# A change to a kernel

A Trainium2 kernel in Tile. Each change is traced through the code before it is run; then its result is given, and at the end why.

## The inputs

From the reference program:

~~~python
D_MODEL = 2048
BATCH = 1
SEQ = 256
DEPTH = 2
ML_HEADS = 4
ML_DIM = D_MODEL // 16
ML_WIDTH = ML_HEADS * ML_DIM
ML_CONV = 3
FORGET_BIAS_LO = 3.0
FORGET_BIAS_HI = 6.0
NEG_INIT = -1e30
RET_HEADS = 4
RET_QK = D_MODEL // 32
RET_V = D_MODEL // 16
RET_WIDTH = RET_HEADS * RET_V
RET_DECAY_BASE = 5.0
MLA_HEADS = 8
MLA_NOPE = D_MODEL // 16
ROPE_DIM = D_MODEL // 32
MLA_V = D_MODEL // 16
MLA_Q_RANK = D_MODEL // 4
MLA_KV_RANK = D_MODEL // 8
MLA_WIDTH = MLA_HEADS * MLA_V
MIX_WIDTH = ML_WIDTH + RET_WIDTH + MLA_WIDTH
IN_SIZES = (ML_WIDTH, ML_WIDTH, ML_WIDTH, ML_WIDTH, 4 * ML_HEADS,
            RET_HEADS * RET_QK, RET_HEADS * RET_QK, RET_WIDTH, RET_WIDTH,
            MLA_Q_RANK, MLA_KV_RANK, ROPE_DIM)
IN_WIDTH = sum(IN_SIZES)
D_FF = 4 * D_MODEL
CHUNK = 128
Q_BLOCK = 128
ROPE_THETA = 10000.0
EPS = 1e-6
kernel_name = 'hybrid_mlstm_retention_mla_encoder'
_drawn_inputs = setup_inputs
def setup_inputs(seed: int = 0) -> dict:
    key = jax.random.key(seed)
    ks = jax.random.split(key, 20)
    def nrm(k, shape, scale):
        return jax.random.normal(k, shape, jnp.float32) * scale
    def gain(k, shape):
        return 1.0 + 0.02 * jax.random.normal(k, shape, jnp.float32)
    x = nrm(ks[0], (BATCH, SEQ, D_MODEL), 1.0)
    positions = (jax.random.randint(ks[1], (BATCH, 1), 0, 1024, dtype=jnp.int32)
                 + jnp.arange(SEQ, dtype=jnp.int32)[None, :]).astype(jnp.int32)
    forget = jnp.linspace(FORGET_BIAS_LO, FORGET_BIAS_HI, ML_HEADS, dtype=jnp.float32)
    zeros = jnp.zeros((ML_HEADS,), jnp.float32)
    b_gates = jnp.concatenate([zeros, forget, zeros, forget])[None, :] + nrm(ks[2], (DEPTH, 4 * ML_HEADS), 0.1)
    return {
        'x': x,
        'positions': positions,
        'g_mix': gain(ks[3], (DEPTH, D_MODEL)),
        'w_in': nrm(ks[4], (DEPTH, D_MODEL, IN_WIDTH), D_MODEL ** -0.5),
        'b_gates': b_gates,
        'w_conv': nrm(ks[5], (DEPTH, ML_CONV, 2 * ML_WIDTH), ML_CONV ** -0.5),
        'g_ml_out': gain(ks[6], (DEPTH, ML_WIDTH)),
        'g_ret_out': gain(ks[7], (DEPTH, RET_WIDTH)),
        'g_q_norm': gain(ks[8], (DEPTH, MLA_Q_RANK)),
        'w_q_up': nrm(ks[9], (DEPTH, MLA_Q_RANK, MLA_HEADS * (MLA_NOPE + ROPE_DIM)), MLA_Q_RANK ** -0.5),
        'g_kv_norm': gain(ks[10], (DEPTH, MLA_KV_RANK)),
        'w_kv_up': nrm(ks[11], (DEPTH, MLA_KV_RANK, MLA_HEADS * (MLA_NOPE + MLA_V)), MLA_KV_RANK ** -0.5),
        'w_out': nrm(ks[12], (DEPTH, MIX_WIDTH, D_MODEL), MIX_WIDTH ** -0.5),
        'g_ffn': gain(ks[13], (DEPTH, D_MODEL)),
        'w_ff1': nrm(ks[14], (DEPTH, D_MODEL, D_FF), D_MODEL ** -0.5),
        'w_ff2': nrm(ks[15], (DEPTH, D_FF, D_MODEL), D_FF ** -0.5),
        'g_final': gain(ks[16], (D_MODEL,)),
    }
def setup_inputs(seed=0):
    import zlib
    import numpy as np
    out = dict(_drawn_inputs(seed))
    spreads = {}
    factors = {'g_mix': 2.853,
     'g_ml_out': 32.978,
     'g_ret_out': 7.621,
     'g_q_norm': 8.0,
     'g_kv_norm': 8.0,
     'g_final': 24.76,
     'g_ffn': 4.563}
    for name, (base, spread) in spreads.items():
        noise = np.random.default_rng([zlib.crc32(name.encode()), seed]).standard_normal(out[name].shape)
        drawn = base * np.exp(spread * noise) if base else spread * noise
        out[name] = jnp.asarray(drawn.astype(out[name].dtype))
    for name, factor in factors.items():
        out[name] = (out[name] * factor).astype(out[name].dtype)
    return out
~~~

## The kernel

This version passes the check below. Parts that the changes do not touch are left out, as marked.

~~~python
import math
from contextlib import ExitStack
import numpy as np
import concourse.bass as bass
import concourse.tile as tile
from concourse import mybir
from concourse._compat import with_exitstack
F32 = mybir.dt.float32
F32R = mybir.dt.float32r
I32 = mybir.dt.int32
AF = mybir.ActivationFunctionType
ALU = mybir.AluOpType
AX = mybir.AxisListType
PSUM = bass.MemoryType.PSUM
P = 128
S = 256
D = 2048
DEPTH = 2
KT = D // P
IN_W = 4432
FF = 4 * D
NGRP = 8
CH = 1024
EPS = 1e-6
NEG = -1e30
ML_SCALE = 128 ** -0.5
MLA_SCALE = 192 ** -0.5
NRAW = 4
NHL = 4
C_MASK = 0
C_DEC = 256
C_SC = 768
C_FREQ = 784
C_W = 816
G_MIX, G_FFN, G_ML, G_RET, G_Q, G_KV, W_CONV, B_GATE, PAR_W = 0, 16, 32, 36, 40, 44, 46, 70, 86
def weight_plan():
    plan = []
    def nat(key, l, mat, kts, c0, w):
        per = max(1, CH // w)
        if not plan:
            kts0, kts = kts[:2], kts[2:]
            chunks = [([k], c0, w) for k in kts0]
        else:
            chunks = []
        chunks += [(kts[i:i + per], c0, w) for i in range(0, len(kts), per)]
        plan.append((key, l, mat, chunks))
    def stat(key, l, mat, kts, tiles):
        per = CH // P
        pairs = [(t, k) for t in tiles for k in kts]
        chunks = [pairs[i:i + per] for i in range(0, len(pairs), per)]
        plan.append((key, l, mat, chunks))
    k16 = list(range(16))
    kout = [8, 9, 10, 11, 12, 13, 14, 15, 0, 1, 2, 3, 4, 5, 6, 7]
    for l in range(DEPTH):
        nat("c_q", l, "w_in", k16, 1024, 512)
        nat("c_kv", l, "w_in", k16, 1536, 336)
        nat("r_qk", l, "w_in", k16, 1872, 512)
        for h in range(0, 8, 4):
            stat(("kn", h), l, "w_kv_up", [0, 1], [h, h + 1, h + 2, h + 3])
        for b in range(2):
            nat(("v", b), l, "w_kv_up", [0, 1], 1024 + 512 * b, 512)
        for h in range(0, 8, 2):
            stat(("qn", h), l, "w_q_up", [0, 1, 2, 3], [h, h + 1])
        nat("qr", l, "w_q_up", [0, 1, 2, 3], 1024, 512)
        nat("r_v", l, "w_in", k16, 2896, 512)
        stat("ml_q", l, "w_in", k16, [0, 1, 2, 3])
        stat("ml_k", l, "w_in", k16, [4, 5, 6, 7])
        nat("ml_v", l, "w_in", k16, 2384, 512)
        nat("ml_o", l, "w_in", k16, 3408, 512)
        nat("r_g", l, "w_in", k16, 3920, 512)
        for part, kk in (("a", kout[:8]), ("b", kout[8:])):
            for b in range(2):
                nat(("out" + part, b), l, "w_out", kk, 512 * b, 512)
        for b in range(2, 4):
            nat(("out", b), l, "w_out", kout, 512 * b, 512)
        def ff1(g, i):
            f = g * 8 + 2 * i
            if g == 0 and i == 0:
                for half in range(2):
                    for t in range(2):
                        stat(("ff1", f + t, half), l, "w_ff1", k16[8 * half:8 * half + 8], [f + t])
            else:
                stat(("ff1", f), l, "w_ff1", k16, [f, f + 1])
        def ff2(g, b):
            nat(("ff2", g, b), l, "w_ff2", [g * 8 + i for i in range(8)], 512 * b, 512)
        for i in range(4):
            ff1(0, i)
        for g in range(NGRP):
            for i in range(4):
                if g + 1 < NGRP:
                    ff1(g + 1, i)
                ff2(g, i)
    return plan
def chunk_width(chunk):
    if isinstance(chunk, tuple):
        return len(chunk[0]) * chunk[2]
    return len(chunk) * P
def in_columns():
    r = np.arange
    return np.concatenate([
        r(0, 1024), r(3600, 4112), r(4112, 4432), r(2048, 2064), r(2064, 2576),
        r(1024, 1536), r(2576, 3088), r(1536, 2048), r(3088, 3600)])
def q_up_columns():
    c = np.arange(1536).reshape(8, 192)
    return np.concatenate([c[:, :128].reshape(-1), c[:, 128:].reshape(-1)])
def kv_up_columns():
    c = np.arange(2048).reshape(8, 256)
    return np.concatenate([c[:, :128].reshape(-1), c[:, 128:].reshape(-1)])
def lay_out_weights(inputs):
    mats = {}
    for l in range(DEPTH):
        mats["w_in", l] = np.asarray(inputs["w_in"])[l][:, in_columns()]
        mats["w_q_up", l] = np.asarray(inputs["w_q_up"])[l][:, q_up_columns()]
        mats["w_kv_up", l] = np.asarray(inputs["w_kv_up"])[l][:, kv_up_columns()]
        for n in ("w_out", "w_ff1", "w_ff2"):
            mats[n, l] = np.asarray(inputs[n])[l]
    plan = weight_plan()
    total = sum(P * chunk_width(c) for _, _, _, cs in plan for c in cs)
    flat = np.empty(total, np.float32)
    off = 0
    for _, l, mat, chunks in plan:
        m = mats[mat, l].reshape(-1, P, mats[mat, l].shape[1])
        for c in chunks:
            w = chunk_width(c)
            dst = flat[off:off + P * w].reshape(P, w)
            if isinstance(c, tuple):
                kts, c0, cw = c
                for i, k in enumerate(kts):
                    dst[:, i * cw:(i + 1) * cw] = m[k][:, c0:c0 + cw]
            else:
                for i, (t, k) in enumerate(c):
                    dst[:, i * P:(i + 1) * P] = m[k][:, t * P:(t + 1) * P]
            off += P * w
    return flat
def constants():
    c = np.zeros((P, C_W), np.float64)
    s = np.arange(P)[:, None]
    l = np.arange(P)[None, :]
    fwd = np.where(s <= l, 0.0, NEG)
    bwd = np.where(s >= l, 0.0, NEG)
    c[:, C_MASK:C_MASK + 256] = np.concatenate([fwd, bwd], axis=1)
    gam = np.float32(1.0) - np.exp2(np.float32(-5.0) - np.arange(4, dtype=np.float32))
    lg = np.log(gam.astype(np.float64)).astype(np.float32).astype(np.float64)
    lr = lg[::-1]
    i = np.arange(P, dtype=np.float64)
    for h in range(4):
        dec = (np.where(s <= l, np.exp(np.where(s <= l, l - s, 0) * lg[h]), 0.0)
               + np.where(s >= l, np.exp(np.where(s >= l, s - l, 0) * lr[h]), 0.0))
        c[:, C_DEC + h * P:C_DEC + (h + 1) * P] = dec * 0.125
        c[:, C_SC + h] = np.exp((128 - i) * lr[h])
        c[:, C_SC + 4 + h] = np.exp((127 - i) * lg[h]) * 0.125
        c[:, C_SC + 8 + h] = np.exp((i + 1) * lg[h])
        c[:, C_SC + 12 + h] = np.exp(i * lr[h]) * 0.125
    c[:, C_FREQ:C_FREQ + 32] = (10000.0 ** (-np.arange(32) / 32.0))[None, :]
    return c.astype(np.float32)
def lay_out_params(inputs):
    out = np.empty((P, P + DEPTH * PAR_W), np.float32)
    out[:, :P] = np.eye(P, dtype=np.float32)
    for l in range(DEPTH):
        def cols(name):
            return np.asarray(inputs[name])[l].reshape(-1, P).T
        o = out[:, P + l * PAR_W:P + (l + 1) * PAR_W]
        o[:, G_MIX:G_MIX + 16] = cols("g_mix")
        o[:, G_FFN:G_FFN + 16] = cols("g_ffn")
        o[:, G_ML:G_ML + 4] = cols("g_ml_out")
        o[:, G_RET:G_RET + 4] = cols("g_ret_out")
        o[:, G_Q:G_Q + 4] = cols("g_q_norm")
        o[:, G_KV:G_KV + 2] = cols("g_kv_norm")
        wc = np.asarray(inputs["w_conv"])[l].reshape(3, 8, P)
        o[:, W_CONV:W_CONV + 24] = wc.transpose(2, 1, 0).reshape(P, 24)
        o[:, B_GATE:B_GATE + 16] = np.asarray(inputs["b_gates"])[l][None, :]
    return out
class Stream:
    def __init__(self, nc, pool, w, plan):
        self.nc, self.pool, self.w = nc, pool, w
        self.sizes = [chunk_width(c) for _, _, _, cs in plan for c in cs]
        self.offs = np.concatenate([[0], np.cumsum([P * s for s in self.sizes])]).tolist()
        self.raw, self.parts = {}, {}
        self.nload = self.nprep = 0
    def load(self, upto):
        while self.nload < min(upto, len(self.sizes)):
            i = self.nload
            f = self.sizes[i]
            t = self.pool.tile([P, CH], F32, name=f"wraw{i}", tag="wraw", bufs=NRAW)
            self.nc.sync.dma_start(
                out=t[:, :f], in_=self.w[self.offs[i]:self.offs[i + 1]].rearrange("(p f) -> p f", p=P))
            self.raw[i] = t
            self.nload += 1
    def prep(self, upto):
        while self.nprep < min(upto, len(self.sizes)):
            i = self.nprep
            f = self.sizes[i]
            self.load(i + 1)
            raw = self.raw.pop(i)
            hi = self.pool.tile([P, CH], F32R, name=f"whi{i}", tag="whi", bufs=NHL)
            lo = self.pool.tile([P, CH], F32R, name=f"wlo{i}", tag="wlo", bufs=NHL)
            self.nc.scalar.activation(hi[:, :f], raw[:, :f], AF.Copy)
            self.nc.vector.tensor_tensor(lo[:, :f], raw[:, :f], hi[:, :f].bitcast(F32), op=ALU.subtract)
            self.parts[i] = (hi, lo)
            self.nprep += 1
            self.load(i + 1 + NRAW)
    def get(self, i):
        self.prep(i + NHL - 1)
        self.parts.pop(i - 1, None)
        return self.parts[i]
@with_exitstack
def encoder_kernel(ctx: ExitStack, tc: tile.TileContext, xin, posin, w, par, const, gfin, out, dump=None):
    nc = tc.nc
    plan = weight_plan()
    one = ctx.enter_context(tc.tile_pool(name="one", bufs=1))
    wp = ctx.enter_context(tc.tile_pool(name="wp", bufs=4))
    ap = ctx.enter_context(tc.tile_pool(name="ap", bufs=1))
    sp = ctx.enter_context(tc.tile_pool(name="sp", bufs=2))
    pm = ctx.enter_context(tc.tile_pool(name="pm", bufs=4, space=PSUM))
    pside = ctx.enter_context(tc.tile_pool(name="pside", bufs=4, space=PSUM))
    dp = ctx.enter_context(tc.tile_pool(name="dp", bufs=2, space=bass.MemoryType.DRAM))
    ctx.enter_context(tc.manual_schedule())
    V, A, T = nc.vector, nc.scalar, nc.tensor
    ws = Stream(nc, wp, w, plan)
    cst = one.tile([P, C_W], F32, name="cst")
    head = one.tile([P, P + DEPTH * PAR_W], F32, name="head")
    pos = one.tile([P, 2], I32, name="pos")
    xx = one.tile([P, 2, D], F32, name="xx")
    x = [xx[:, t, :] for t in range(2)]
    xT = one.tile([P, KT, 2, S], F32R, name="xT")
    cosf = one.tile([P, 2, 64], F32, name="cosf")
    sinf = one.tile([P, 2, 64], F32, name="sinf")
    ss = one.tile([P, 2, 4], F32, name="ss")
    rs = one.tile([P, 2], F32, name="rs")
    rs2 = one.tile([P, 2], F32, name="rs2")
# ... lines 231 to 241 left out
    warm = sp.tile([P, 512], mybir.dt.bfloat16, name="warm", tag="junk", bufs=1)
    V.memset(warm, 0.0)
    wps = pm.tile([P, 512], F32, name="wps", tag="m")
    for _ in range(8):
        T.matmul(wps, lhsT=warm[:, :P], rhs=warm, start=True, stop=True)
    def bank(name):
        return pside.tile([P, 512], F32, name=name, tag="s")
    def sumsq(src, acc, width):
        junk = sp.tile([P, 512], mybir.dt.bfloat16, name="junk", tag="junk", bufs=1)
        A.activation(junk[:, :width], src, AF.Square, accum_out=acc)
    def rsqrt(dst, src, n, scale):
        nt = sp.tile([P, 3, n], F32, name="nt", tag=f"nt{n}", bufs=2 if n == 2 else 1)
        v, y, a = nt[:, 0, :], nt[:, 1, :], nt[:, 2, :]
        iv = a.bitcast(I32)
        V.tensor_scalar(v, src, scale, EPS, op0=ALU.mult, op1=ALU.add)
        V.tensor_scalar(iv, v.bitcast(I32), 1, None, op0=ALU.arith_shift_right)
        V.tensor_scalar(y.bitcast(I32), iv, -1.0, float(0x5f3759df), op0=ALU.mult, op1=ALU.add)
        for it in range(3):
            yield 1.0
            V.tensor_tensor(a, y, y, op=ALU.mult)
            V.scalar_tensor_tensor(a, a, -0.5, v, op0=ALU.mult, op1=ALU.mult)
            V.scalar_tensor_tensor(dst if it == 2 else y, a, 1.5, y, op0=ALU.add, op1=ALU.mult)
    def split(*items):
        for hi, lo, src, *g in items:
            A.activation(hi, src, AF.Copy, **({"scale": g[0]} if g else {}))
        for hi, lo, src, *g in items:
            if g:
                V.scalar_tensor_tensor(lo, src, g[0], hi.bitcast(F32), op0=ALU.mult, op1=ALU.subtract)
            else:
                V.tensor_tensor(lo, src, hi.bitcast(F32), op=ALU.subtract)
    def tr(dst, src, n=P):
        T.transpose(dst, src, ident[:n, :n])
    def mm(ps, lhsT, rhs, start=True, stop=True):
        T.matmul(ps, lhsT=lhsT, rhs=rhs, start=start, stop=stop)
    side = []
    now = [0.0]
    class Task:
        def __init__(self, gen, after, delay):
            self.gen, self.after, self.delay = gen, after, delay
            self.n, self.done, self.ready = 0, False, None
        def free(self):
            for d in self.after:
                d, n = d if isinstance(d, tuple) else (d, 1 << 30)
                if not d.done and d.n < n:
                    return False
            if self.ready is None:
                self.ready = now[0] + self.delay
            return True
        def step(self):
            try:
                w = next(self.gen)
                self.n += 1
                self.ready = now[0] + (1.0 if w is None else w)
            except StopIteration:
                self.done = True
                side.remove(self)
        def finish(self, n=1 << 30):
            for d in self.after:
                d, m = d if isinstance(d, tuple) else (d, 1 << 30)
                d.finish(m)
            while not self.done and self.n < n:
                self.step()
    def add(gen, after=(), delay=0.0):
        t = Task(gen, list(after), delay)
        side.append(t)
        return t
    def pump(us, most=2):
        now[0] += us
        for t in list(side):
            if most and t.free() and t.ready <= now[0]:
                t.step()
                most -= 1
    def finish(t):
        t.finish()
    chunk_no = [0]
    def nat_steps(chunks, ps, lh, ll, base, first, last):
# ... lines 318 to 333 left out
    def nat(chunks, lh, ll, evac):
        ps = [pm.tile([P, 512], F32, name="pm", tag="m") for _ in range(2)]
        nat_steps(chunks, ps, lh, ll, 0, True, True)
        evac(ps)
    def stat(chunks, kts, rh, rl, dst):
        for c in chunks:
            hi, lo = ws.get(chunk_no[0])
            for i, (t, k) in enumerate(c):
                whi, wlo = hi[:, i * P:(i + 1) * P], lo[:, i * P:(i + 1) * P]
                o = dst(t)
                ha, la = rh(k), rl(k)
                mm(o, whi, ha, k == kts[0], False)
                mm(o, whi, la, False, False)
                mm(o, wlo, ha, False, k == kts[-1])
                if i % 4 == 3:
                    pump(12 * 256 / 2400)
            chunk_no[0] += 1
    xt_task = {}
    def xboth(k):
        if k // 4 in xt_task:
            xt_task[k // 4].finish(1 + k % 4 // 2)
        return xT[:, k, :, :]
    def xh(k):
        return xboth(k)[:, 0, :]
    def xl(k):
        return xboth(k)[:, 1, :]
    def make_xT(b, g0, l, wait):
        for pr in range(2):
            ps = bank("xt")
            for j in range(2):
                k = 4 * b + 2 * pr + j
                for t in range(2):
                    tr(ps[:, j * S + t * P:j * S + (t + 1) * P], x[t][:, k * P:(k + 1) * P])
            k = 4 * b + 2 * pr
            split(*[(xT[:, k + j, 0, :], xT[:, k + j, 1, :], ps[:, j * S:(j + 1) * S],
                     prm[:, l, g0 + k + j:g0 + k + j + 1]) for j in range(2)])
            yield 0.8 if pr == 0 else wait
        for t in range(2):
            sumsq(x[t][:, b * 512:(b + 1) * 512], ss[:, t, b:b + 1], 512)
    def token_scale(square):
        tot = sp.tile([P, 2], F32, name="tot", tag="tot")
# ... lines 375 to 379 left out
        rows = dp.tile([2, P], F32, name="rs_rows")
        rsb = sp.tile([P, 2, P], F32, name="rsb", tag="rsb", bufs=1)
        scale_rows.append(rsb)
        yield 2.4
        nc.scalar.dma_start(out=rows.rearrange("t p -> p t"), in_=rs)
        yield 8.0
        nc.scalar.dma_start(out=rsb, in_=rows.unsqueeze(0).broadcast_to([P, 2, P]))
    def new_xT(b, g0, l, square, wait=0.8):
        xt_task[b] = add(make_xT(b, g0, l, wait), [(xt_task[b - 1], 2)] if b else [])
        if b == 3:
            xt_last[:] = [add(token_scale(square), xt_task.values(), 1.2)]
    xt_last = []
    scale_rows = []
    def rope_tables():
        TWO_PI = 2 * math.pi
        pf = sp.tile([P, 2], F32, name="pf", tag="pf", bufs=1)
        ang = sp.tile([P, 2, 32], F32, name="ang", tag="pT", bufs=1)
        kk = ap.tile([P, 2, 32], F32, name="kk", tag="kr")
        kh = sp.tile([P, 2, 32], F32, name="kh", tag="rp1", bufs=1)
# ... lines 399 to 412 left out
        for _ in range(4):
            m, e = math.frexp(rem)
            q = math.ldexp(math.floor(m * 2 ** 11) / 2 ** 11, e)
            parts.append(q)
            rem -= q
        for q in parts:
# ... lines 419 to 430 left out
    def rope(dst, src, t, n):
        t1 = sp.tile([P, 512], F32, name="rp1", tag="rp1", bufs=1)[:, :n * 64]
        t2 = ap.tile([P, 512], F32, name="rp2", tag="sgx")[:, :n * 64]
# ... lines 434 to 443 left out
    def hflat(tl):
        return tl.rearrange("p a b -> p (a b)")
    def layer(l):
        g = prm[:, l, :]
        L = {}
        def ev_cq(ps):
            L["cq"] = ap.tile([P, 2, 512], F32, name="cq", tag="nat", bufs=2)
            L["sq"] = sp.tile([P, 2, 2], F32, name="sq", tag="sq", bufs=1)
            for t in range(2):
                A.activation(L["cq"][:, t, :], ps[t], AF.Copy, scale=rs[:, t:t + 1])
                sumsq(L["cq"][:, t, :], L["sq"][:, 0, t:t + 1], 512)
        def cq_task():
            cq = L["cq"]
            L["chi"] = ap.tile([P, 6, S], F32R, name="chi", tag="hhi", bufs=2)
            L["clo"] = ap.tile([P, 6, S], F32R, name="clo", tag="hlo", bufs=2)
            r = sp.tile([P, 2], F32, name="rcq", tag="rcq", bufs=1)
# ... lines 460 to 462 left out
            yield 5.0
            for pr in range(2):
                ps = bank("cqt")
                for j in range(2):
                    k = 2 * pr + j
                    for t in range(2):
                        tr(ps[:, j * S + t * P:j * S + (t + 1) * P], cq[:, t, k * P:(k + 1) * P])
                split(*[(L["chi"][:, k, :], L["clo"][:, k, :], ps[:, (k % 2) * S:(k % 2 + 1) * S],
                         g[:, G_Q + k:G_Q + k + 1]) for k in (2 * pr, 2 * pr + 1)])
                yield 1.5
        def ev_ckv(ps):
            L["ckv"] = ap.tile([P, 2, 512], F32, name="ckv", tag="nat", bufs=2)
            L["gt"] = sp.tile([P, 2, 16], F32, name="gt", tag="gt", bufs=1)
            for t in range(2):
                A.activation(L["ckv"][:, t, :320], ps[t][:, :320], AF.Copy, scale=rs[:, t:t + 1])
                V.scalar_tensor_tensor(L["gt"][:, t, :], ps[t][:, 320:336], rs[:, t:t + 1],
                                       g[:, B_GATE:B_GATE + 16], op0=ALU.mult, op1=ALU.add)
                sumsq(L["ckv"][:, t, :256], L["sq"][:, 1, t:t + 1], 256)
        def ckv_task():
            ckv = L["ckv"]
            r = sp.tile([P, 2], F32, name="rckv", tag="rckv", bufs=1)
# ... lines 484 to 494 left out
            kr = ap.tile([P, 2, P], F32, name="kr", tag="kr")
            krh = L["krh"] = ap.tile([P, S], F32R, name="krh", tag="krh")
            krl = L["krl"] = ap.tile([P, S], F32R, name="krl", tag="krl")
# ... lines 498 to 506 left out
        def qr_task():
            qr = L["qr"]
            qd = ap.tile([P, 2, 8, 2, 64], F32, name="qd", tag="hlo", bufs=2)
# ... lines 510 to 514 left out
            qrT = L["qrT"] = ap.tile([P, 8, S], F32R, name="qrT", tag="hhi", bufs=2)
            for pr in range(4):
                ps = bank("qrt")
                for j in range(2):
                    for t in range(2):
                        tr(ps[:, j * S + t * P:j * S + (t + 1) * P],
                           qd[:, t, 2 * pr + j, :, :].rearrange("p i c -> p (i c)"))
                o = hflat(qrT[:, 2 * pr:2 * pr + 2, :])
                A.activation(o, ps, AF.Copy)
                V.tensor_tensor(o[64:128, :], ps[64:128, :], o[64:128, :].bitcast(F32), op=ALU.subtract)
                yield 1.2
        def mla_head(h):
            qT, kT, qrT, krh, krl, v = L["qT"], L["kT"], L["qrT"], L["krh"], L["krl"], L["v"]
            if h == 0:
                L["y1"] = (ap.tile([P, 8, S], F32R, name="yhi1", tag="hhi", bufs=2),
                           ap.tile([P, 8, S], F32R, name="ylo1", tag="hlo", bufs=2))
            yhi, ylo = L["y1"]
            ps = bank("sc")
            for t in range(2):
                tk = slice(t * P, (t + 1) * P)
                o = ps[:, t * S:(t + 1) * S]
                mm(o, qT[:, h, tk], kT[:, h, :], True, False)
                mm(o, qrT[:, h, tk], krh, False, False)
                mm(o, qrT[0:64, h, tk], krl[0:64, :], False, True)
            mx = sp.tile([P, 4], F32, name="mx", tag="mx")
            sm = sp.tile([P, 4], F32, name="sm", tag="sm")
            V.tensor_reduce(mx[:, 0:2], ps.rearrange("p (t k) -> p t k", t=2), axis=AX.X, op=ALU.max)
            V.tensor_scalar(mx[:, 2:4], mx[:, 0:2], -MLA_SCALE, None, op0=ALU.mult)
            yield 1.2
            pr = sp.tile([P, 2, S], F32, name="pr", tag="pr")
            for t in range(2):
                A.activation(pr[:, t, :], ps[:, t * S:(t + 1) * S], AF.Exp, scale=MLA_SCALE,
                             bias=mx[:, 2 + t:3 + t], accum_out=sm[:, t:t + 1])
            yield 1.2
            V.reciprocal(sm[:, 2:4], sm[:, 0:2])
            for t in range(2):
                V.tensor_scalar(pr[:, t, :], pr[:, t, :], sm[:, 2 + t:3 + t], None, op0=ALU.mult)
            yield 2.4
            ps = bank("pt")
            for k in range(2):
                for t in range(2):
                    tr(ps[:, k * S + t * P:k * S + (t + 1) * P], pr[:, t, k * P:(k + 1) * P])
            pT = sp.tile([P, 2, S], F32, name="pT", tag="pT", bufs=1)
            A.activation(hflat(pT), ps, AF.Copy)
            yield 1.2
            ps = bank("o")
            for k in range(2):
                mm(ps[:, :S], v[:, k, h * P:(h + 1) * P], pT[:, k, :], k == 0, k == 1)
            split((yhi[:, h, :], ylo[:, h, :], ps[:, :S]))
        def gate_task():
# ... lines 565 to 571 left out
            R = lambda n, w, tag: ap.tile([4, w], F32, name=n, tag=tag)
# ... lines 573 to 591 left out
            def seg(tl, d, ch):
                a = tl[:, d * S + ch * P:d * S + (ch + 1) * P]
                return a if d == 0 else a[:, ::-1]
# ... lines 595 to 606 left out
            sc = sp.tile([4, 4], F32, name="gsc", tag="gsc", bufs=1)
# ... lines 608 to 620 left out
            L["Mx"] = dp.tile([4, 512], F32, name="mx_rows")
# ... lines 622 to 631 left out
            L["col"] = sp.tile([P, 40], F32, name="col", tag="col", bufs=1)
            V.tensor_copy(L["col"], ps[:, :40])
        def ev_qk(i, pr, ps):
            if "mt" not in L:
                L["mt"] = ap.tile([P, 2, 4, S], F32, name="mt", tag="hlo", bufs=2)
            V.tensor_tensor(L["mt"][:, i, 2 * pr:2 * pr + 2, :], ps.rearrange("p (a b) -> p a b", a=2),
                            hflat(scale_rows[-1]).unsqueeze(1).broadcast_to([P, 2, S]), op=ALU.mult)
        def conv_task(i):
            xt = L["mt"][:, i]
            o = ap.tile([P, 4, S], F32, name="mqk", tag=f"mqk{i}")
            L["mT", i] = o
            for h in range(4):
                wc = g[:, W_CONV + (4 * i + h) * 3:W_CONV + (4 * i + h) * 3 + 3]
                oh, xh_ = o[:, h, :], xt[:, h, :]
                V.tensor_scalar(oh, xh_, wc[:, 1:2], None, op0=ALU.mult)
                V.scalar_tensor_tensor(oh[:, 1:S], xh_[:, 0:S - 1], wc[:, 0:1], oh[:, 1:S],
                                       op0=ALU.mult, op1=ALU.add)
                V.scalar_tensor_tensor(oh[:, 0:S - 1], xh_[:, 1:S], wc[:, 2:3], oh[:, 0:S - 1],
                                       op0=ALU.mult, op1=ALU.add)
                yield 1.2
            for j in range(2):
                sg = ap.tile([P, 512], F32, name="sg", tag="sgx")
                o2 = hflat(o[:, 2 * j:2 * j + 2, :])
                A.activation(sg, o2, AF.Sigmoid)
                yield 1.2
                V.scalar_tensor_tensor(o2, o2, ML_SCALE if i == 0 else 1.0, sg, op0=ALU.mult, op1=ALU.mult)
        def ev_mlv(ps):
            finish(gat)
            v = ap.tile([P, 2, 4, 129], F32, name="mlv", tag="mlv")
            L["mlv"] = v
            V.memset(v[:, :, :, 128:129].rearrange("p a b c -> p (a b c)"), 1.0)
            for t in range(2):
                A.activation(v[:, t, :, 0:128], ps[t].rearrange("p (h c) -> p h c", h=4), AF.Copy,
                             scale=rs[:, t:t + 1])
        def ml_head(h):
            qT, kT, v, col, mx = L["mT", 0], L["mT", 1], L["mlv"], L["col"], L["Mx"]
            if "hy" not in L:
                L["hy"] = ap.tile([P, 2, 2, 4, P], F32, name="hy", tag="big1")
                L["hs"] = sp.tile([P, 2, 4], F32, name="hs", tag="hs", bufs=1)
            hb, hs = L["hy"][:, 0], L["hs"]
            wt = sp.tile([P, 768], F32, name="wt", tag="pr")
            nc.scalar.dma_start(out=wt[:, :512], in_=mx[h:h + 1, :].broadcast_to([P, 512]))
            yield 4.0
            for i, j, d in ((4, 2, 1), (5, 1, 0), (0, 0, 0), (3, 3, 1)):
                V.tensor_tensor(wt[:, i * P:(i + 1) * P], wt[:, j * P:(j + 1) * P],
                                cst[:, C_MASK + d * P:C_MASK + (d + 1) * P], op=ALU.add)
            yield 2.4
            for i, cc in enumerate((0, 32, 36, 12, 8, 4)):
                A.activation(wt[:, i * P:(i + 1) * P], wt[:, i * P:(i + 1) * P], AF.Exp, bias=col[:, cc + h:cc + h + 1])
            yield 1.2
            ps = bank("st")
            for t in range(2):
                mm(ps[:, t * S:(t + 1) * S], kT[:, h, t * P:(t + 1) * P], qT[:, h, :], True, True)
            yield 1.2
            V.tensor_tensor(wt[:, :512], wt[:, :512], ps, op=ALU.mult)
            for i, o in ((4, 0), (5, 384)):
                V.tensor_tensor(wt[:, i * P:(i + 1) * P], wt[:, i * P:(i + 1) * P], ps[:, o:o + P], op=ALU.mult)
            yield 2.4
            pn = []
            for d, terms in enumerate((((0, 0, 0), (1, 0, 1), (1, 1, 5)), ((0, 0, 4), (0, 1, 2), (1, 1, 3)))):
                pn.append(bank("num"))
                for j, (l_, s_, i) in enumerate(terms):
                    mm(pn[d][:, l_ * 129:(l_ + 1) * 129], wt[:, i * P:(i + 1) * P], v[:, s_, h, :],
                       j == 0 or terms[j - 1][0] != l_, j == 2 or terms[j + 1][0] != l_)
                yield 1.2
            dn = sp.tile([P, 8], F32, name="dn", tag="dn")
            den, r = dn[:, 0:4], dn[:, 4:8]
            for d in range(2):
                V.tensor_copy(den[:, 2 * d:2 * d + 2], pn[d][:, 128:258:129])
            V.scalar_tensor_tensor(r, den, -1.0, den, op0=ALU.mult, op1=ALU.max)
            V.tensor_tensor(r, r, col[:, 16 + h:32:4], op=ALU.max)
            V.reciprocal(r, r)
            for t in range(2):
                V.tensor_scalar(hb[:, t, h, :], pn[0][:, t * 129:t * 129 + P], r[:, t:t + 1], None, op0=ALU.mult)
                V.scalar_tensor_tensor(hb[:, t, h, :], pn[1][:, t * 129:t * 129 + P], r[:, 2 + t:3 + t],
                                       hb[:, t, h, :], op0=ALU.mult, op1=ALU.add)
            yield 2.4
            for t in range(2):
                sumsq(hb[:, t, h, :], hs[:, t, h:h + 1], P)
        def ev_gate(name, silu):
            def ev(ps):
                o = ap.tile([P, 2, 512], F32, name=name, tag="nat", bufs=2)
                L[name] = o
                for t in range(2):
                    A.activation(o[:, t, :], ps[t], AF.Sigmoid, scale=rs[:, t:t + 1])
                    if silu:
                        V.scalar_tensor_tensor(o[:, t, :], ps[t], rs[:, t:t + 1], o[:, t, :],
                                               op0=ALU.mult, op1=ALU.mult)
            return ev
        def y0():
            if "y0" not in L:
                L["y0"] = (ap.tile([P, 8, S], F32R, name="yhi0", tag="hhi", bufs=2),
                           ap.tile([P, 8, S], F32R, name="ylo0", tag="hlo", bufs=2))
            return L["y0"]
        def head_out(src, stat_, gate, k0, g0):
            yhi, ylo = y0()
            r = sp.tile([P, 2, 4], F32, name="hr", tag="hr", bufs=1)
            yield from rsqrt(r.rearrange("p a b -> p (a b)"), stat_.rearrange("p a b -> p (a b)"), 8, 1.0 / P)
            yield 1.0
            for t in range(2):
                for h in range(4):
                    V.scalar_tensor_tensor(src[:, t, h, :], src[:, t, h, :], r[:, t, h:h + 1],
                                           gate[:, t, h * P:(h + 1) * P], op0=ALU.mult, op1=ALU.mult)
                yield 1.2 + t
            for pr in range(2):
                ps = bank("ht")
                for j in range(2):
                    h = 2 * pr + j
                    for t in range(2):
                        tr(ps[:, j * S + t * P:j * S + (t + 1) * P], src[:, t, h, :])
                split(*[(yhi[:, k0 + h, :], ylo[:, k0 + h, :], ps[:, (h % 2) * S:(h % 2 + 1) * S],
                         g[:, g0 + h:g0 + h + 1]) for h in (2 * pr, 2 * pr + 1)])
                yield 1.2
        def ev_rqk(ps):
            L["rqk"] = ap.tile([P, 2, 512], F32, name="rqk", tag="rqk")
            for t in range(2):
                A.activation(L["rqk"][:, t, :], ps[t], AF.Copy, scale=rs[:, t:t + 1])
        def rqk_task():
            for t in range(2):
                rope(L["rqk"][:, t, :], L["rqk"][:, t, :], t, 8)
                yield 2.5
        def ev_rv(ps):
            L["rv"] = ap.tile([P, 2, 512], F32, name="rv", tag="rv")
            for t in range(2):
                A.activation(L["rv"][:, t, :], ps[t], AF.Copy, scale=rs[:, t:t + 1])
        def ret_task():
            rqk, v = L["rqk"], L["rv"]
            sc = ap.tile([P, 2, 512], F32, name="rsc", tag="big3")
            for t in range(2):
                V.tensor_tensor(sc[:, t, :].rearrange("p (h c) -> p h c", c=64),
                                rqk[:, t, :].rearrange("p (h c) -> p h c", c=64),
                                cst[:, C_SC + 8 * t:C_SC + 8 * t + 8].unsqueeze(2).broadcast_to([P, 8, 64]),
                                op=ALU.mult)
                yield 1.2 + t
            rT = ap.tile([P, 6, S], F32, name="rT", tag="big2")
            for pr in range(3):
                ps = bank("rt")
                src = sc if pr == 2 else rqk
                for j in range(2):
                    cc = (pr % 2) * 256 + j * P
                    for t in range(2):
                        tr(ps[:, j * S + t * P:j * S + (t + 1) * P], src[:, t, cc:cc + P])
                A.activation(hflat(rT[:, 2 * pr:2 * pr + 2, :]), ps, AF.Copy)
                yield 1.2
            R = ap.tile([P, 2, 2, P], F32, name="rR", tag="sgx")
            for pair in range(2):
                ps = bank("rst")
                for d in range(2):
                    for j in range(2):
                        h = 2 * pair + j
                        mm(ps[:, (2 * d + j) * P:(2 * d + j + 1) * P],
                           sc[:, d, 256 + pair * P:256 + (pair + 1) * P], v[:, d, h * P:(h + 1) * P], True, True)
                for j in range(2):
                    hp = slice(j * 64, j * 64 + 64)
                    A.activation(R[hp, pair, :, :], ps[hp, :].rearrange("p (d j c) -> p d j c", d=2, j=2)[:, :, j, :],
                                 AF.Copy)
                yield 1.2
            L["rT"], L["rR"] = rT, R
            L["ys"] = sp.tile([P, 2, 4], F32, name="ys", tag="ys", bufs=1)
        def ret_head(h):
            v, rT, R, ys = L["rv"], L["rT"], L["rR"], L["ys"]
            yb = L["hy"][:, 1]
            hp = slice((h % 2) * 64, (h % 2) * 64 + 64)
            ps = bank("rs")
            for t in range(2):
                tk = slice(t * P, (t + 1) * P)
                mm(ps[:, tk], rT[hp, 2 + h // 2, tk], rT[hp, h // 2, tk], True, True)
            sd = sp.tile([P, 2, P], F32, name="sd", tag="pT", bufs=1)
            dec = cst[:, C_DEC + h * P:C_DEC + (h + 1) * P].unsqueeze(1).broadcast_to([P, 2, P])
            V.tensor_tensor(sd, ps[:, :S].rearrange("p (t c) -> p t c", t=2), dec, op=ALU.mult)
            yield 2.0
            ps = bank("ry")
            for t in range(2):
                o = ps[:, t * P:(t + 1) * P]
                mm(o, sd[:, t, :], v[:, t, h * P:(h + 1) * P], True, False)
                mm(o, rT[hp, 4 + h // 2, t * P:(t + 1) * P], R[hp, h // 2, 1 - t, :], False, True)
            A.activation(yb[:, :, h, :], ps[:, :S].rearrange("p (t c) -> p t c", t=2), AF.Copy)
            for t in range(2):
                sumsq(yb[:, t, h, :], ys[:, t, h:h + 1], P)
        it = iter([p for p in plan if p[1] == l])
        take = lambda: next(it)[3]
        chi = lambda o: (lambda k: L["chi"][:, o + k, :])
        clo = lambda o: (lambda k: L["clo"][:, o + k, :])
        nat(take(), xh, xl, ev_cq)
        cqt = add(cq_task(), delay=3.0)
        nat(take(), xh, xl, ev_ckv)
        ckt = add(ckv_task(), [(cqt, 1)] + tables, 2.0)
        gat = add(gate_task(), [ckt], 1.0)
        nat(take(), xh, xl, ev_rqk)
        finish(ckt)
        L["qT"] = ap.tile([P, 8, S], F32, name="qT", tag="big1")
        L["kT"] = ap.tile([P, 8, S], F32, name="kT", tag="big2")
        L["v"] = ap.tile([P, 2, 1024], F32, name="v", tag="big3")
        for h in range(0, 8, 4):
            ps = [pm.tile([P, 512], F32, name="pm", tag="m") for _ in range(2)]
            stat(take(), [0, 1], chi(4), clo(4),
                 lambda t: ps[(t - h) // 2][:, (t - h) % 2 * S:((t - h) % 2 + 1) * S])
            for j in range(2):
                A.activation(hflat(L["kT"][:, h + 2 * j:h + 2 * j + 2, :]), ps[j], AF.Copy)
        for b in range(2):
            def ev_v(ps):
                for t in range(2):
                    A.activation(L["v"][:, t, b * 512:(b + 1) * 512], ps[t], AF.Copy)
            nat(take(), chi(4), clo(4), ev_v)
        for h in range(0, 8, 2):
            ps = pm.tile([P, 512], F32, name="pm", tag="m")
            stat(take(), [0, 1, 2, 3], chi(0), clo(0), lambda t: ps[:, (t - h) * S:(t - h + 1) * S])
            A.activation(hflat(L["qT"][:, h:h + 2, :]), ps, AF.Copy)
        def ev_qr(ps):
            L["qr"] = ap.tile([P, 2, 512], F32, name="qr", tag="nat", bufs=2)
            for t in range(2):
                A.activation(L["qr"][:, t, :], ps[t], AF.Copy)
        nat(take(), chi(0), clo(0), ev_qr)
        qrt = add(qr_task(), [ckt], 2.0)
        heads = []
        for h in range(8):
            dep = [qrt, ckt] if h == 0 else [(heads[-1], 2)] + heads[-2:-1]
            heads.append(add(mla_head(h), dep, 1.2))
        rqt = add(rqk_task(), heads[2:3], 1.0)
        nat(take(), xh, xl, ev_rv)
        finish(qrt)
        cv = []
        for i in range(2):
            chunks = take()
            for pr in range(2):
                ps = pm.tile([P, 512], F32, name="pm", tag="m")
                stat(chunks[4 * pr:4 * pr + 4], list(range(16)), xh, xl,
                     lambda t: ps[:, t % 2 * S:(t % 2 + 1) * S])
                ev_qk(i, pr, ps)
            cv.append(add(conv_task(i), [rqt, gat] + cv, 2.0))
        nat(take(), xh, xl, ev_mlv)
        mlh = []
        for h in range(4):
            dep = [cv[1], gat, heads[-1]] if h == 0 else [(mlh[-1], 3)] + [(t, 7) for t in mlh[-2:-1]]
            mlh.append(add(ml_head(h), dep, 2.0))
        ret = add(ret_task(), [rqt, cv[1], heads[-1]], 2.0)
        reth = []
        for h in range(4):
            reth.append(add(ret_head(h), [ret, (mlh[0], 2)] + reth[-1:]))
        def ev_so(ps):
            ev_gate("so", False)(ps)
        nat(take(), xh, xl, ev_so)
        mlo = add(late(lambda: head_out(L["hy"][:, 0], L["hs"], L["so"], 0, G_ML)), [mlh[-1]], 2.0)
        nat(take(), xh, xl, ev_gate("sg_r", True))
        reto = add(late(lambda: head_out(L["hy"][:, 1], L["ys"], L["sg_r"], 4, G_RET)), [mlo, reth[-1]], 2.0)
        def yh(k):
            finish(heads[k - 8] if k >= 8 else mlo if k < 4 else reto)
            return (L["y0"] if k < 8 else L["y1"])[0][:, k % 8, :]
        def yl(k):
            return (L["y0"] if k < 8 else L["y1"])[1][:, k % 8, :]
        def ev_x(b, scale=None):
            def ev(ps):
                xs = slice(b * 512, (b + 1) * 512)
                for t in range(2):
                    if scale is None:
                        V.tensor_tensor(x[t][:, xs], ps[t], x[t][:, xs], op=ALU.add)
                    else:
                        V.scalar_tensor_tensor(x[t][:, xs], ps[t], scale[:, t:t + 1], x[t][:, xs],
                                               op0=ALU.mult, op1=ALU.add)
            return ev
        pss = [[pm.tile([P, 512], F32, name="pm", tag="m") for _ in range(2)] for _ in range(2)]
        for b in range(2):
            nat_steps(take(), pss[b], yh, yl, 0, True, False)
        for b in range(2):
            nat_steps(take(), pss[b], yh, yl, 0, False, True)
            ev_x(b)(pss[b])
            new_xT(b, G_FFN, l, True)
        for b in range(2, 4):
            nat(take(), yh, yl, ev_x(b))
            new_xT(b, G_FFN, l, True)
        hts = {}
        def ff_evac(f, ps):
            gi, i = divmod(f, 8)
            if i == 0:
                hts[gi] = (ap.tile([P, 8, S], F32R, name="hhi", tag="hhi", bufs=2),
                           ap.tile([P, 8, S], F32R, name="hlo", tag="hlo", bufs=2))
            hh, hl = hts[gi]
            r = sp.tile([P, S], F32, name="fr", tag="pr")
            q = sp.tile([P, S], F32, name="fq", tag="pT", bufs=1)
            A.activation(r, ps[:, S:], AF.Copy)
            V.tensor_tensor(r, ps[:, :S], r, op=ALU.add)
            V.scalar_tensor_tensor(q, r, 0.0, r, op0=ALU.max, op1=ALU.mult)
            split((hh[:, i, :], hl[:, i, :], q))
        def ff_tile(ps, chunk, first, last):
            hi, lo = ws.get(chunk_no[0])
            for j, (_, k) in enumerate(chunk):
                whi, wlo = hi[:, j * P:(j + 1) * P], lo[:, j * P:(j + 1) * P]
                both = xboth(k)
                end = last and j == len(chunk) - 1
                if end:
                    mm(ps[:, :S], wlo, both[:, 0, :], False, False)
                mm(ps, whi, hflat(both), first and j == 0, end)
                if not end:
                    mm(ps[:, :S], wlo, both[:, 0, :], False, False)
                if j % 4 == 3:
                    pump(12 * 256 / 2400)
            chunk_no[0] += 1
        def ff1(gi, i):
            f = gi * 8 + 2 * i
            if gi == 0 and i == 0:
                ps = [bank("f") for _ in range(2)]
                for half in range(2):
                    for t in range(2):
                        ff_tile(ps[t], take()[0], half == 0, half == 1)
                        if half == 1:
                            ff_evac(f + t, ps[t])
            else:
                chunks = take()
                for t in range(2):
                    ps = bank("f")
                    for half in range(2):
                        ff_tile(ps, chunks[2 * t + half], half == 0, half == 1)
                    ff_evac(f + t, ps)
        def ff2(gi, b):
            hh, hl = hts[gi]
            lh, ll = lambda k: hh[:, k % 8, :], lambda k: hl[:, k % 8, :]
            if l == DEPTH - 1 and gi == NGRP - 1 and b == 3:
                last_block(take(), lh, ll)
                return
            if b == 0:
                finish(xt_last[-1])
            nat(take(), lh, ll, ev_x(b, rs2))
            if gi == NGRP - 1:
                if l + 1 < DEPTH:
                    new_xT(b, G_MIX, l + 1, False)
                else:
                    add(final_part(b))
        for i in range(4):
            ff1(0, i)
        for gi in range(NGRP):
            for i in range(4):
                if gi + 1 < NGRP:
                    ff1(gi + 1, i)
                ff2(gi, i)
    def late(f):
        yield from f()
    fin = {}
    def final_part(b):
        if b == 0:
            fin["g"] = ap.tile([P, D], F32, name="gf", tag="big1")
            nc.scalar.dma_start(out=fin["g"], in_=gfin)
        xs = slice(b * 512, (b + 1) * 512)
        yield 2.0
        for t in range(2):
            sumsq(x[t][:, xs], ss[:, t, b:b + 1], 512)
        yield 4.0
        for t in range(2):
            V.tensor_tensor(x[t][:, xs], x[t][:, xs], fin["g"][:, xs], op=ALU.mult)
    def last_block(chunks, lh, ll):
        parts = []
        for c in chunks:
            hi, lo = ws.get(chunk_no[0])
            chunk_no[0] += 1
            parts += [(k, hi[:, i * 512:(i + 1) * 512], lo[:, i * 512:(i + 1) * 512]) for i, k in enumerate(c[0])]
        sq = sp.tile([P, 2, 5], F32, name="sqf", tag="sqf", bufs=1)
        for t in range(2):
            tot, v, root = sq[:, t, 2:3], sq[:, t, 3:4], sq[:, t, 4:5]
            tk = slice(t * P, (t + 1) * P)
            for hf in range(2):
                cs = slice(hf * 256, hf * 256 + 256)
                xs = slice(1536 + hf * 256, 1792 + hf * 256)
                ps = pm.tile([P, 512], F32, name="pm", tag="m")
                for k, whi, wlo in parts:
                    st, en = k == parts[0][0], k == parts[-1][0]
                    mm(ps[:, :256], lh(k)[:, tk], whi[:, cs], st, False)
                    mm(ps[:, :256], lh(k)[:, tk], wlo[:, cs], False, False)
                    mm(ps[:, :256], ll(k)[:, tk], whi[:, cs], False, en)
                    pump(3 * 256 / 2400)
                V.scalar_tensor_tensor(x[t][:, xs], ps[:, :256], rs2[:, t:t + 1], x[t][:, xs],
                                       op0=ALU.mult, op1=ALU.add)
                sumsq(x[t][:, xs], sq[:, t, hf:hf + 1], 256)
                if hf == 0:
                    while side:
                        side[0].finish()
                else:
                    V.tensor_reduce(tot, ss[:, t, 0:3], axis=AX.X, op=ALU.add)
                    V.tensor_tensor(tot, tot, sq[:, t, 0:1], op=ALU.add)
                    V.tensor_scalar(tot, tot, 1.0 / D, EPS, op0=ALU.mult, op1=ALU.add)
                    A.activation(root, sq[:, t, 1:2], AF.Sqrt, scale=1.0 / D, bias=tot)
                    V.scalar_tensor_tensor(v, sq[:, t, 1:2], 1.0 / D, tot, op0=ALU.mult, op1=ALU.add)
            r = rs[:, t:t + 1]
            V.reciprocal(r, root)
            V.tensor_tensor(tot, r, r, op=ALU.mult)
            V.scalar_tensor_tensor(tot, tot, -0.5, v, op0=ALU.mult, op1=ALU.mult)
            V.scalar_tensor_tensor(r, tot, 1.5, r, op0=ALU.add, op1=ALU.mult)
            tok = slice(t * P, (t + 1) * P)
# ... lines 1018 to 1028 left out
    ws.prep(1)
    xt_task[0].finish(1)
    tables = [add(rope_tables(), [xt_task[3]])]
    for l in range(DEPTH):
        layer(l)
def device_arrays(inputs):
    return {
        "x": np.ascontiguousarray(np.asarray(inputs["x"]).reshape(S, D)),
        "pos": np.ascontiguousarray(np.asarray(inputs["positions"]).reshape(2, P).T),
        "w": lay_out_weights(inputs),
        "par": lay_out_params(inputs),
        "const": constants(),
        "gfin": np.ascontiguousarray(np.broadcast_to(np.asarray(inputs["g_final"])[None, :], (P, D))),
    }
def kernel(**inputs):
# ... lines 1044 to 1047 left out
    for name, a in device_arrays(inputs).items():
        arrays[f"in_{name}_dram"] = a
        args.append(nc.dram_tensor(f"in_{name}_dram", a.shape, mybir.dt.from_np(a.dtype),
                                   kind="ExternalInput").ap())
    args.append(nc.dram_tensor("out_0_dram", (S, D), F32, kind="ExternalOutput").ap())
# ... lines 1053 to 1057 left out
~~~

## The check

Each version is built for the chip and then run in the instruction-level simulator with its race detector on. The run must end, and the outputs must be finite and agree with the reference within bounds. A version can fail by a data race, a semaphore race, a deadlock, NaN or inf, wrong values, a read of memory that it has not written, or a refusal by the build. The simulator fills memory that was never written with NaN and refuses most reads of bytes that still belong to an earlier tile. Tile gives a tile its slot at its first write; tiles of one tag take their slots in the order in which the code first writes them, while other ready work may be reordered; a deadlock over slots is found when the kernel is built.

## Change 1, to the kernel above

~~~diff
--- before.py
+++ after.py
@@ -62,10 +62,10 @@
         for h in range(0, 8, 2):
             stat(("qn", h), l, "w_q_up", [0, 1, 2, 3], [h, h + 1])
         nat("qr", l, "w_q_up", [0, 1, 2, 3], 1024, 512)
-        nat("r_v", l, "w_in", k16, 2896, 512)
         stat("ml_q", l, "w_in", k16, [0, 1, 2, 3])
         stat("ml_k", l, "w_in", k16, [4, 5, 6, 7])
         nat("ml_v", l, "w_in", k16, 2384, 512)
+        nat("r_v", l, "w_in", k16, 2896, 512)
         nat("ml_o", l, "w_in", k16, 3408, 512)
         nat("r_g", l, "w_in", k16, 3920, 512)
         for part, kk in (("a", kout[:8]), ("b", kout[8:])):
@@ -847,23 +847,26 @@
         for h in range(8):
             dep = [qrt, ckt] if h == 0 else [(heads[-1], 2)] + heads[-2:-1]
             heads.append(add(mla_head(h), dep, 1.2))
-        rqt = add(rqk_task(), heads[2:3], 1.0)
-        nat(take(), xh, xl, ev_rv)
-        finish(qrt)
+        rqt = add(rqk_task(), heads[:1], 1.0)
         cv = []
         for i in range(2):
             chunks = take()
+            pss = []
             for pr in range(2):
                 ps = pm.tile([P, 512], F32, name="pm", tag="m")
                 stat(chunks[4 * pr:4 * pr + 4], list(range(16)), xh, xl,
                      lambda t: ps[:, t % 2 * S:(t % 2 + 1) * S])
-                ev_qk(i, pr, ps)
+                pss.append(ps)
+            finish(qrt)
+            for pr in range(2):
+                ev_qk(i, pr, pss[pr])
             cv.append(add(conv_task(i), [rqt, gat] + cv, 2.0))
         nat(take(), xh, xl, ev_mlv)
         mlh = []
         for h in range(4):
             dep = [cv[1], gat, heads[-1]] if h == 0 else [(mlh[-1], 3)] + [(t, 7) for t in mlh[-2:-1]]
             mlh.append(add(ml_head(h), dep, 2.0))
+        nat(take(), xh, xl, ev_rv)
         ret = add(ret_task(), [rqt, cv[1], heads[-1]], 2.0)
         reth = []
         for h in range(4):
~~~

### Trace

1. Hunk by hunk.
 - `weight_plan`: the `r_v` entry moves from after `qr` to after `ml_v`. This touches the order of the flat weights and of `take()`.
 - `rqt` now depends on `heads[:1]`, not `heads[2:3]`. It touches `rqk` and the rope temporaries (tags `rp1`, `sgx`).
 - `nat(take(), xh, xl, ev_rv)` and the early `finish(qrt)` leave their place. `finish(qrt)` now follows both `stat` calls of each `i`.
 - Both banks of `i` (tag `m`, four slots) are kept in `pss`, then evacuated by `ev_qk` into `mt` (tag `hlo`, two slots).
 - The `ev_rv` pass stands after the `ml_head` tasks are added and before `ret`.

2. Do plan and consumer agree? The plan reads `qr, ml_q, ml_k, ml_v, r_v, ml_o, r_g`. The code takes `ev_qr`, the loop i=0, i=1, `ev_mlv`, `ev_rv`, `ev_so`, `sg_r`. They agree in both layers. `lay_out_weights` and `Stream` use the same plan, and the column start 2896 moves with its entry.

3. Does the lambda over `ps` hit the wrong bank? `stat` calls `dst(t)` at once, within the same trip. For i=0, pr=0, chunks 0..3 hold tiles 0 and 1; pr=1 holds tiles 2 and 3. For i=1 the tiles are 4..7, and `t % 2` gives halves 0 and 1. `pss[pr]` then matches `2 * pr` in `ev_qk`. The later `pss = [[...` only rebinds the name after use.

4. Can holding two banks starve tag `m`? i=0 uses two slots and i=1 the other two. The two banks of `ev_mlv` follow the `ev_qk` reads of i=0 in program order. The peak is four, and no matmul needs a bank whose reader is issued after it.

5. Does `mt` come before `qd` in `hlo`? The order is `clo`, `qd`, then `ylo1` and `mt` in either order, then `ylo0`. `finish(qrt)` issues all transposes that read `qd` before the first `ev_qk`. `clo` is last read in the `qr` pass. So both slots have releases before the third and fourth tiles, even if the head 0 task writes `ylo1` first. `ylo0` is written in `head_out`, after `mlh[-1]`, hence after `cv[1]`, the last reader of `mt`; its slot is free then. Slots come from a free pool, so the `ylo1`/`mt` order does not decide. In `hhi`, `chi` and `qrT` give way to `yhi1` and `yhi0` as the heads end.

6. Is the row scale present when `ev_qk` runs sooner? `scale_rows[-1]` is filled by `token_scale`, whose waits total about 10 us after `rs`. Before the first `ev_qk` stand the passes c_q, c_kv, r_qk, the up-projections and now both `ml_q` halves. At 6 matmuls of 512 columns per pump, r_qk alone is about 20 us. Lines 375 to 379 are left out, but the remaining DMA steps are printed.

7. Does the earlier `rqt` collide in `sgx` or `rp1`? The printed `rope` is no generator: its two temporaries cannot span a yield. `sg` in `conv_task` does span one, but `conv_task` depends on `rqt`. `rR` comes after `cv[1]`. `gate_task` has left-out tags; `qr_task`, which depends only on `ckt`, lies in time between, and its own rope lines are left out, so that part cannot be fully read. `rqk` itself is written by `ev_rqk` long before.

8. Who writes `rv` before the first read? `ret_task` reads `L["rv"]` when its generator first runs, and `ret` is added after the `ev_rv` pass. `ret_head` waits on `ret`. Pumps inside that pass can run only conv, mla and ml heads, none of which reads `rv`. In layer 1 the old `rv` was last read by layer 0's `ret_head`, finished before the output projection.

9. Side banks and shared tags with the new overlap: `ml_head` holds `st` across a yield and two `num` banks; two heads in flight hold three. `ret_task` and `ret_head` use each bank within one step, so four suffice. `hy` (`big1`), `rT` (`big2`) and `rsc` (`big3`) all wait for `heads[-1]`. `wt` (`pr`, two slots) is bounded by `(t, 7)`, after both `num` groups.

10. Could `mlo.finish()` be forced with `mlh[2]` stopped at step 3, since a dependency asks only 3? `cv[1]` is now added about 20 us sooner, and the ml heads get the r_v, ml_o and r_g passes before `kout` reaches k below 4. The slack grows.

11. Forecast: no fault was found. The riskiest new access is the `mt` write into `hlo` beside the pending `qd`, closed by `finish(qrt)` before `ev_qk`. The remaining doubt is the left-out tags of `gate_task`. The version is expected to pass.

Verdict before the run: it passes the check (chance of passing: 86 in 100).

### Result

The version passed the check.

## Why change 1 passed

A near version deadlocked:

~~~text
DeadlockException: Deadlock detected!
Tile rp2_1871 (needed by I-1873, InstTensorTensor from kernel.py::439) is waiting for a slot of tag 'sgx' of pool 'ap' (bufs=1); all of that tag's slots are held by sg_1804.
Tile wraw56_1907 (needed by I-1908, InstDMACopy from kernel.py::185) is waiting for a slot of tag 'wraw' of pool 'wp' (bufs=4); all of that tag's slots are held by wraw52_1702, wraw53_1758, wraw54_1810, wraw55_1862.
If the tiles on a line above must be live at the same time, raise bufs= for their tag or give some of them another tag.
  line 1056, in kernel: with tile.TileContext(nc) as tc:
~~~

From that version to this one:

~~~diff
--- before.py
+++ after.py
@@ -848,5 +848,5 @@
             dep = [qrt, ckt] if h == 0 else [(heads[-1], 2)] + heads[-2:-1]
             heads.append(add(mla_head(h), dep, 1.2))
-        rqt = add(rqk_task(), heads[2:3], 1.0)
+        rqt = add(rqk_task(), heads[:1], 1.0)
         cv = []
         for i in range(2):
@@ -861,5 +861,5 @@
             for pr in range(2):
                 ev_qk(i, pr, pss[pr])
-            cv.append(add(conv_task(i), [qrt, gat] + cv, 2.0))
+            cv.append(add(conv_task(i), [rqt, gat] + cv, 2.0))
         nat(take(), xh, xl, ev_mlv)
         mlh = []
~~~

Tag `sgx` of pool `ap` has one slot, shared by `sg` in `conv_task`, `rp2` in `rope` and `rR` in `ret_task`. `conv_task` writes `sg` with the Sigmoid, yields, and only in the next step reads it in `V.scalar_tensor_tensor(o2, ...)`. If a `rope` call is issued inside that yield, its `rp2` needs the slot while the read that frees it stands later in Vector's issue order.

The near version let conv start on `[qrt, gat] + cv` while `rqt` waited for `heads[2:3]`. Its message shows the result: `rp2_1871`, needed by a tensor_tensor, waits for `sgx`, held by `sg_1804`. The `wraw` line is likely a consequence: the `lo` subtraction that frees raw chunks is also on Vector.

Here `cv.append(add(conv_task(i), [rqt, gat] + cv, 2.0))` puts every `rope` of `rqk_task` before any `sg`; `heads[:1]` lets `rqt` finish earlier, so conv is not held long. The `rope` of `qr_task` is closed by `finish(qrt)` ahead of that line, `rR` by `cv[1]`, and the second conv by `+ cv`. The conv dependency is the original kernel's own line. The one-slot rule is in the message and the code's tags.

On a chip. No chip run of this version is shown, and a pass in the simulator leaves that open.

The trace in hindsight. The forecast was right. Step 7 decided it: it saw that "`sg` in `conv_task` does span one" yield and quoted the closing dependency on `rqt`. Step 11 nevertheless ranked `mt` in `hlo` as riskiest; the near run failed at `sgx`.

Step 8 claims more than the code guarantees in "finished before the output projection": `kout` takes 8 to 15 first, and the printed `yh` forces `reto` only at k of 4 to 7, in the second half. Its list of tasks that the pumps "can run only" also omits `rqk_task`, which no printed line finishes before the `ev_rv` pass; it does not read `rv` either. The conclusion about `rv` stands.

Step 7 left the `rope` of `qr_task` open, though the printed `finish(qrt)` closes it for conv. Steps 6, 7 and 11 rested partly on left-out lines. The pass settles, for this schedule, the `gate_task` tags, the row scale's timing and step 10's slack for `mlh[2]`.

To carry over. When a change moves tasks that share a one-slot tag, find each tile held across a yield and check that every other user of the tag is finished before it or issued after its last reader.
